# A change to a kernel

A Trainium2 kernel in raw Bass. Each change is traced through the code before it is run; then its result is given, and at the end why.

## The inputs

From the reference program:

~~~python
D_MODEL = 2048
BATCH = 1
SEQ = 256
DEPTH = 1
DEC_BATCH = 8
DEC_SEQ = 1
PAST_LEN = 1024
PAGE_SIZE = 128
D_MIX = D_MODEL
D_ATT = D_MIX // 2
HD_ATT = 64
H_ATT = D_ATT // HD_ATT
DIL_PATTERNS = ((128, 1), (512, 4), (2048, 16))
WIN_MAX = max(w for w, _ in DIL_PATTERNS)
ATT_BLOCK = max(w // d for w, d in DIL_PATTERNS)
D_GLA_V = D_MIX - D_ATT
H_GLA = 4
D_GLA_K = D_GLA_V // 2
DK_GLA = D_GLA_K // H_GLA
DV_GLA = D_GLA_V // H_GLA
GATE_RANK = 16
GATE_TAU = 16.0
GLA_CHUNK = 64
D_FF = ((8 * D_MODEL // 3 + 255) // 256) * 256
NORM_EPS = 1e-6
PROJ_SIZES = (D_ATT, D_ATT, D_ATT, D_GLA_K, D_GLA_K, D_GLA_V, D_GLA_V, GATE_RANK)
D_PROJ = sum(PROJ_SIZES)
kernel_name = "hymba_dilated_gla_macaron_step"
_drawn_inputs = setup_inputs
def setup_inputs(seed: int = 0) -> dict:
    key = jax.random.key(seed)
    ks = jax.random.split(key, 24)
    f32 = jnp.float32
    WB = min(WIN_MAX, PAST_LEN)
    nrm = lambda k, shape, s: jax.random.normal(k, shape, f32) * s
    gain = lambda k, shape: 1.0 + 0.02 * jax.random.normal(k, shape, f32)
    return {
        "x_prompt": nrm(ks[0], (BATCH, SEQ, D_MODEL), 1.0),
        "x_sample": nrm(ks[1], (DEC_BATCH, DEC_SEQ, D_MODEL), 1.0),
        "cache_att_k": nrm(ks[2], (DEPTH, DEC_BATCH, WB, H_ATT, HD_ATT), 1.0),
        "cache_att_v": nrm(ks[3], (DEPTH, DEC_BATCH, WB, H_ATT, HD_ATT), 1.0),
        "state_gla": nrm(ks[4], (DEPTH, DEC_BATCH, H_GLA, DK_GLA, DV_GLA), 2.0),
        "g_ffn1": gain(ks[5], (DEPTH, D_MODEL)),
        "w_ffn1_in": nrm(ks[6], (DEPTH, D_MODEL, 2 * D_FF), D_MODEL ** -0.5),
        "w_ffn1_out": nrm(ks[7], (DEPTH, D_FF, D_MODEL), D_FF ** -0.5),
        "g_mix": gain(ks[8], (DEPTH, D_MODEL)),
        "w_in": nrm(ks[9], (DEPTH, D_MODEL, D_PROJ), D_MODEL ** -0.5),
        "w_gate2": nrm(ks[10], (DEPTH, GATE_RANK, D_GLA_K), GATE_RANK ** -0.5),
        "b_gate2": nrm(ks[11], (DEPTH, D_GLA_K), 0.1),
        "g_att_out": gain(ks[12], (DEPTH, D_ATT)),
        "g_gla_out": gain(ks[13], (DEPTH, DV_GLA)),
        "w_out": nrm(ks[14], (DEPTH, D_MIX, D_MODEL), D_MIX ** -0.5),
        "g_ffn2": gain(ks[15], (DEPTH, D_MODEL)),
        "w_ffn2_in": nrm(ks[16], (DEPTH, D_MODEL, 2 * D_FF), D_MODEL ** -0.5),
        "w_ffn2_out": nrm(ks[17], (DEPTH, D_FF, D_MODEL), D_FF ** -0.5),
        "g_final": gain(ks[18], (D_MODEL,)),
    }
def setup_inputs(seed=0):
    import zlib
    import numpy as np
    out = dict(_drawn_inputs(seed))
    spreads = {}
    factors = {'g_ffn1': 4.832, 'g_att_out': 5.309, 'g_gla_out': 7.575, 'g_ffn2': 8.0, 'g_final': 2.838}
    for name, (base, spread) in spreads.items():
        noise = np.random.default_rng([zlib.crc32(name.encode()), seed]).standard_normal(out[name].shape)
        drawn = base * np.exp(spread * noise) if base else spread * noise
        out[name] = __import__('jax').numpy.asarray(drawn.astype(out[name].dtype))
    for name, factor in factors.items():
        out[name] = (out[name] * factor).astype(out[name].dtype)
    return out
~~~

## The kernel

This version passes the check below. Parts that the changes do not touch are left out, as marked.

~~~python
import math
from contextlib import ExitStack
import concourse.bass as bass
from concourse import mybir
F32 = mybir.dt.float32
F32R = mybir.dt.float32r
U8 = mybir.dt.uint8
ACT = mybir.ActivationFunctionType
ALU = mybir.AluOpType
AX_X = mybir.AxisListType.X
P = 128
D = 2048
KT = D // P
TP, TS = 256, 8
T = TP + TS
D_FF = 5632
FT = D_FF // P
D_ATT, H_ATT, HD = 1024, 16, 64
AT_T = D_ATT // P
H_GLA, DK, DV = 4, 128, 256
D_GK, D_GV = H_GLA * DK, H_GLA * DV
RANK = 16
TAU = 16.0
# ... lines 24 to 34 left out
CK_T, CN_T = 2, 4
CW = CN_T * P
FI_BLOCKS = D_FF // CW
FI_BODY = 2 * KT // CK_T
# ... lines 39 to 53 left out
    for half in ("gla", "att"):
# ... lines 55 to 63 left out
    before, n = {}, 0
# ... lines 65 to 184 left out
def layer_step(nc, x_prompt, x_sample, cache_k, cache_v, state, g_ffn1, w1_in, w1_out, g_mix, w_in,
# ... lines 186 to 190 left out
    with ExitStack() as ctx:
        base = (nc.sbuf_base + 63) // 64 * 64
        ctx.enter_context(nc.sbuf_tensor("arena", [P, (212800 - 64) // 4], F32))
# ... lines 194 to 204 left out
        xh, xl = sb("xh", [KT, T], F32R), sb("xl", [KT, T], F32R)
        raw = sb("raw", [RING, CK_T, CW])
        wh, wl = sb("wh", [RING, CK_T, CW], F32R), sb("wl", [RING, CK_T, CW], F32R)
        ident = sb("ident", [P])
        ones = sb("ones", [4, 1])
        eps = sb("eps", [1])
# ... lines 211 to 214 left out
        all_gains = sb("all_gains", [4 * KT + AT_T + DV // P])
        gains = all_gains[:, 0:4 * KT].rearrange("p (n k) -> p n k", k=KT)
# ... lines 217 to 221 left out
        tiny = sb("tiny", [64])
# ... lines 223 to 229 left out
        xn = at("xn", u_at, [2, D])
        xns = at("xns", u_at + 2 * D * 4, [P])
        gain_rows = at("gain_rows", u_at + 3 * D * 4, [P])
# ... lines 233 to 252 left out
        sfin = at("sfin", work + 2 * 4096, [H_GLA, DV])
# ... lines 254 to 257 left out
        mult, mask = sb("mult", [3 * P]), sb("mask", [3 * P])
# ... lines 259 to 261 left out
        prod = at("prod", u_at + (4 * AT_T + 2 * H_GLA + AT_T) * T * 4, [448])
        smult = at("smult", u_at + (4 * AT_T + 2 * H_GLA + AT_T) * T * 4 + 1792, [257])
        rows = at("rows", s_start, [2, 512])
        rows_s = at("rows_s", s_start + 4096, [2, 512])
        sqg = at("sqg", u_at + 3 * AT_T * T * 4, [H_GLA, T])
        rstdg = at("rstdg", u_at + (3 * AT_T + H_GLA) * T * 4, [H_GLA, T])
        gh = at("gh", u_at + 3 * AT_T * T * 4, [AT_T, T], F32R)
        gl = at("gl", u_at + (4 * AT_T + 2 * H_GLA) * T * 4, [AT_T, T], F32R)
        ath = at("ath", u_at + AT_T * T * 4, [AT_T, T], F32R)
        atl = at("atl", u_at + 2 * AT_T * T * 4, [AT_T, T], F32R)
        yn = at("yn", KT * T * 4, [2, D])
        yns = at("yns", KT * T * 4 + 2 * D * 4, [P])
        xst = at("xst", KT * T * 4 + 2 * D * 4 + P * 4, [KT, TS])
        sst = at("sst", KT * T * 4 + 2 * D * 4 + 2 * P * 4, [KT, TS])
        g0 = ctx.enter_context(nc.psum_tensor("g0", [P, 4, 512], F32))
        g1 = ctx.enter_context(nc.psum_tensor("g1", [P, 4, 512], F32))
        groups = (g0, g1)
        def sem(name):
            return ctx.enter_context(nc.semaphore(name))
        def sems(name, n):
            return [sem(f"{name}{i}") for i in range(n)]
        raw_full = sems("raw_full", RING)
        hi_done = sem("hi_done")
        lo_done = sem("lo_done")
        used = sem("used")
        ident_in, consts_in, sconst_in = sem("ident_in"), sem("consts_in"), sem("sconst_in")
        gains_in, gains_full, gains_new = sem("gains_in"), sem("gains_full"), sem("gains_new")
# ... lines 289 to 296 stand in the diff
        mean_full, root_new, rstd_new = sem("mean_full"), sem("root_new"), sem("rstd_new")
        gate_in, gate_silu = sem("gate_in"), sem("gate_silu")
        up_in, u_new = sem("up_in"), sem("u_new")
        uh_new, ul_new = sem("uh_new"), sem("ul_new")
        tiles = sem("tiles")
        proj_new = sem("proj_new")
        full = sems("bank_full", 4)
        free = sems("bank_free", 4)
        vec, act_own = sem("vec"), sem("act_own")
        misc, staged = sem("misc"), sem("staged")
        gate_l, a_exp = sem("gate_l"), sem("a_exp")
        dif_new, dec_new = sem("dif_new"), sem("dec_new")
        qk_new, kd_new = sem("qk_new"), sem("kd_new")
# ... lines 310 to 312 left out
        rows_out, rowss_out, van_out = sems("rows_out", 2), sems("rowss_out", 2), sem("van_out")
        st_in, st_out, kc_in = sems("st_in", 4), sems("st_out", 4), sems("kc_in", 4)
        bc_in = sems("bc_in", 2)
# ... lines 316 to 333 left out
        def filled(eng, step, arg, n=0):
            bank, k = USE[step, arg, n]
            eng.wait_ge(full[bank], k + 1)
            return g1[:, bank, :], free[bank]
        block = ctx.enter_context(nc.Block())
        @block.sync
        def _(sp):
            def load(c, slot, src, shape=None):
                sp.wait_ge(lo_done, c + 1)
# ... lines 343 to 346 left out
                sp.dma_start(dst, src).then_inc(raw_full[slot], 16)
            def rows_of(w, k, n, cols):
                return w[k * P:(k + n) * P, cols].rearrange("(t p) n -> p t n", p=P)
            def ffn_in(w, c0, loaded=0):
                def body(i, k0):
                    for k in range(k0, FI_BODY):
                        j, up = k % (FI_BODY // 2), k // (FI_BODY // 2)
                        load(FI_BODY * i + (c0 + k), (c0 + k) % RING,
                             rows_of(w, CK_T * j, CK_T, bass.ds(CW * i + up * D_FF, CW)))
                body(0, loaded)
                with sp.Fori(1, FI_BLOCKS) as i:
                    body(i, 0)
            def ffn_out_pairs(w, c0):
                with sp.Fori(0, FO_BLOCKS // 2) as i:
                    for k in range(2 * FO_CH):
                        b, j = k // FO_CH, k % FO_CH
                        load(2 * FO_CH * i + (c0 + k), (c0 + k) % RING,
                             rows_of(w, CK_T * j, CK_T, bass.ds(2 * CW * i + b * CW, CW)))
            def load_x(q):
                cols = slice(q * CW, (q + 1) * CW)
                src = x_prompt[0, :, cols].rearrange("(h p) d -> p h d", p=P)
                sp.dma_start(xn[:, :, cols], src).then_inc(x_in[q], 16)
            def load_first(c):
                load(FI1 + c, (FI1 + c) % RING, rows_of(w1_in[0], CK_T * c, CK_T, slice(0, CW)))
# ... lines 371 to 377 stand in the diff
            load_x(3)
            load_first(2)
            load_first(3)
            ffn_in(w1_in[0], FI1, loaded=4)
            ffn_out_pairs(w1_out[0], FO1)
            def load_state(b):
                if b < 4:
                    taken(sp, "state", 1)
                    taken(sp, "gla_out", H_GLA - 1)
                    taken(sp, "level_out", len(LEVELS), 1)
                else:
                    sp.wait_ge(st_out[b % 4], 16)
                    taken(sp, "rec_out", b - 4)
                sp.dma_start(stream[:, b % 4, :].rearrange("p (h v) -> p h v", h=H_GLA),
                             state[0, b].rearrange("h k v -> k h v")).then_inc(st_in[b % 4], 16)
            def load_v_row(b):
                if b < 2:
                    sp.wait_ge(rowss_out[0], 16)
                else:
                    sp.wait_ge(st_new, b - 1)
                sp.dma_start(bcast[:, b % 2, :], rows_v[b:b + 1, :].to_broadcast([P, D_GV])).then_inc(bc_in[b % 2], 16)
            def load_cache(cache, b):
                rows_of = cache[0, b].rearrange("r h d -> r (h d)")
                one, two = (2 * b) % 4, (2 * b + 1) % 4
                sp.dma_start(stream[:, one, :], rows_of[PAST - P:PAST, :]).then_inc(kc_in[one], 16)
                sp.dma_start(stream[0:96, two, :], rows_of[512:896:4, :]).then_inc(kc_in[two], 16)
                sp.dma_start(stream[96:128, two, :], rows_of[0:512:16, :]).then_inc(kc_in[two], 16)
            def load_k(b):
                if b < 2:
                    for t in range(2):
                        sp.wait_ge(st_out[2 * b + t], 32)
                        taken(sp, "rec_out", 4 + 2 * b + t)
                    sp.wait_ge(st_new, TS - 1 + b)
                    for i, (name, _) in enumerate(S_ROWS):
                        if name == "qa":
                            sp.wait_ge(rowss_out[i % 2], 16 * (i // 2 + 1))
                else:
                    sp.wait_ge(sc_new, 2 * (b - 1))
                load_cache(cache_k, b)
                if b >= 2:
                    sp.wait_ge(prod_new, 2 * (b - 1))
                sp.dma_start(bcast[:, b % 2, :], rows_q[b:b + 1, :].to_broadcast([P, D_ATT])).then_inc(bc_in[b % 2], 16)
            def load_v(b):
                if b < 2:
                    sp.wait_ge(sc_new, 2 * TS - 2 + 2 * b)
                else:
                    sp.wait_ge(v_used, b - 1)
                load_cache(cache_v, b)
            for n, (kind, m, j, _) in enumerate(CHUNKS):
# ... lines 427 to 430 left out
                elif kind == "lr":
                    load(c, c % RING, rows_of(w_in[0], KT // 2 * j, KT // 2, slice(CLR, CLR + RANK)),
                         (KT // 2, RANK))
                else:
                    k0 = (AT_T if kind == "gla" else 0) + CK_T * j
                    load(c, c % RING, rows_of(w_out[0], k0, CK_T, slice(m * CW, (m + 1) * CW)))
# ... lines 437 to 447 left out
            for n in range(4):
                half, cols = n // 2, slice(768 * (n % 2), 768 * (n % 2) + 768)
                sp.wait_ge(y_new, n + 1)
                sp.dma_start(y_p[0, half * P:(half + 1) * P, cols], yn[:, half, cols]).then_inc(y_out, 16)
            sp.wait_ge(fin_rows, FO_BLOCKS + 2)
            sp.dma_start(y_s[:, 0, :].rearrange("b (k c) -> k b c", c=P), yns[:, :]).then_inc(y_out, 16)
            sp.wait_ge(y_out, 16 * 7)
        @block.tensor
        def _(pe):
            def multiply(c, slot, rhs, out, first, last, before=None, tile_sems=False):
                pe.wait_ge(lo_done, c + (RING + 1))
                for n in range(CN_T):
                    if before:
                        before(n)
                    for k in range(CK_T):
                        a, b = rhs(k)
                        hi = wh[:, slot, k, n * P:(n + 1) * P]
                        lo = wl[:, slot, k, n * P:(n + 1) * P]
                        pe.matmul(out(n), hi, a, start=first and k == 0, stop=False)
                        pe.matmul(out(n), hi, b, start=False, stop=False)
                        mm = pe.matmul(out(n), lo, a, start=False, stop=last and k == CK_T - 1)
                    if tile_sems and n < CN_T - 1:
                        mm.then_inc(tiles, 1)
                mm.then_inc(used, 1)
            def mean(nth, done):
                pe.wait_ge(ssq_new, 4 * nth)
                pe.wait_ge(consts_in, 16)
                pe.matmul(g1[:, 0, 0:T], ones[:, 1, :].to_broadcast([P, P]), ssq[:, 0, :], start=True, stop=False)
                pe.matmul(g1[:, 0, 0:T], ones[:, 1, :].to_broadcast([P, P]), ssq[:, 1, :], start=False,
# ... lines 477 to 494 stand in the diff
                        if k == FI_BODY // 2:
                            if first:
# ... lines 497 to 503 stand in the diff
                                 lambda n: groups[up][:, n, 0:T], j == 0, j == KT // CK_T - 1,
                                 final_read if k == 0 and first and nth else None)
                body(0, True)
                with pe.Fori(1, FI_BLOCKS) as i:
                    body(i, False)
            def ffn_out_chunk(nth, c, q, j, slot):
                if j % 2 == 0:
                    pe.wait_ge(ul_new, FI_BLOCKS * nth + j // 2 + 1)
                multiply(c, slot, lambda t: (uh[:, CK_T * j + t, :], ul[:, CK_T * j + t, :]),
# ... lines 513 to 537 stand in the diff
                if j == 0:
                    pe.wait_ge((gate_in, up_in)[q % 2], FI_BLOCKS)
                    pe.wait_ge(x_new, q + 3)
                ffn_out_chunk(0, FO1 + k, q, j, (FO1 + k) % RING)
            def fill(step, arg, n=0):
                bank, k = USE[step, arg, n]
                if k:
                    pe.wait_ge(free[bank], k)
                else:
                    pe.wait_ge(x_new, 8)
                return g1[:, bank, :], full[bank]
            NAT = {"vg": 0, "va": 1, "ka": 2, "qa": 3}
            def nat(name, half, grp):
# ... lines 551 to 553 left out
                if half == 2:
                    i = S_ROWS.index((name, grp))
                    pe.wait_ge(staged, i + 1)
                    pe.transpose(out[0:AT_T * TS, 0:P], rows_s[:, i % 2, P:P + AT_T * TS], ident[:, :]).then_inc(done, 1)
                    return
                for t in range(4):
                    mm = pe.transpose(out[:, t * P:(t + 1) * P], proj[name][:, 4 * grp + t, half * P:(half + 1) * P],
                                      ident[:, :])
                mm.then_inc(done, 1)
            def gate(_):
# ... lines 564 to 570 left out
                for h in range(H_GLA):
                    mm = pe.matmul(out[:, h * TS:(h + 1) * TS], wg2[0:RANK + 1, h * DK:(h + 1) * DK],
                                   lowr[0:RANK + 1, TP:T], start=True, stop=True)
                mm.then_inc(done, 1)
            def cumulate(pair):
                out, done = fill("cum", pair)
# ... lines 577 to 579 left out
                for i in range(2):
# ... lines 581 to 583 left out
                    mm = pe.matmul(o[:, P:TP], la[:, 1, h], cumw[:, 0:P], start=False, stop=True,
                                   skip_group_check=True)
                mm.then_inc(done, 1)
            def level_out(n):
                if n < len(LEVELS):
                    pe.wait_ge(qk_new, n + 1)
                for half in range(2):
                    out, done = fill("level_out", n, half)
                    tok = slice(half * P, (half + 1) * P)
                    for i in range(2 if n == 0 else H_GLA):
# ... lines 594 to 600 left out
                        mm = pe.matmul(out[:, i * P:(i + 1) * P], k, q, start=True, stop=True,
                                       skip_group_check=True)
                    mm.then_inc(done, 1)
            def gla_out(h):
# ... lines 605 to 610 left out
                for t in range(2):
# ... lines 612 to 615 left out
                    mm = pe.matmul(o[:, P:TP], vgn[:, 1, v], am[:, h, TP:3 * P], start=False, stop=True,
                                   skip_group_check=True)
                mm.then_inc(done, 1)
            def kd_nat(half):
                out, done = fill("kd_nat", half)
                pe.wait_ge(kd_new, 1)
                for h in range(H_GLA):
                    mm = pe.transpose(out[:, h * P:(h + 1) * P], qe[:, h, half * P:(half + 1) * P],
                                      ident[:, :])
                mm.then_inc(done, 1)
            def state_(pair):
# ... lines 627 to 629 left out
                for i in range(2):
                    h = 2 * pair + i
                    for half in range(2):
                        mm = pe.matmul(out[:, i * DV:(i + 1) * DV], kdn[:, half, h * DK:(h + 1) * DK],
                                       vgn[:, half, h * DV:(h + 1) * DV], start=half == 0, stop=half == 1,
                                       skip_group_check=True)
                mm.then_inc(done, 1)
            def rec_out(b):
                out, done = fill("rec_out", b)
                pe.wait_ge(st_new, b + 1)
                for h in range(H_GLA):
                    for t in range(2):
                        mm = pe.matmul(out[:, 2 * h + t:2 * h + t + 1],
# ... lines 643 to 645 left out
                mm.then_inc(done, 1)
# ... lines 647 to 655 left out
            def probs_t(h):
                out, done = fill("probs_t", h)
                pe.wait_ge(p_new, h + 1)
                for i in range(3):
                    mm = pe.transpose(out[:, i * P:(i + 1) * P], sm[:, h % 2, i * P:(i + 1) * P], ident[:, :])
                mm.then_inc(done, 1)
# ... lines 662 to 692 left out
            def s_value(b):
                pe.wait_ge(weighted, 3 * b + 3)
                for f in range(AT_T):
                    mm = pe.matmul(held["out"][:, f, b:b + 1], stream[:, (2 * b) % 4, f * P:(f + 1) * P],
                                   ones[:, 0, :], start=True, stop=True, skip_group_check=True)
                if b < TS - 1:
                    mm.then_inc(v_used, 1)
                else:
                    mm.then_inc(held["done"], 1)
            def mean_att(_):
                out, done = fill("mean_att", 0)
                pe.wait_ge(asq_new, AT_T + 1)
# ... lines 705 to 714 left out
            for n, (kind, m, j, last) in enumerate(CHUNKS):
                c = MIX + n
                if kind == "lr":
# ... lines 718 to 720 left out
                    for t in range(KT // 2):
# ... lines 722 to 726 left out
                        mm = pe.matmul(lr_out[:, 0:T], lo, xh[:, kt, :], start=False, stop=kt == KT - 1)
                    mm.then_inc(used, 1)
# ... lines 729 to 731 left out
                else:
# ... lines 733 to 743 left out
                    if kind == "in":
                        if m == 0 and j % 2 == 0:
                            pe.wait_ge(xl_new, 4 + j // 2 + 1)
                        rhs = lambda t, j=j: (xh[:, CK_T * j + t, :], xl[:, CK_T * j + t, :])
                        first = j == 0
# ... lines 749 to 751 left out
                    else:
                        pe.wait_ge(atl_new, AT_T + 1)
# ... lines 754 to 798 left out
            def turn_out(q):
                pe.wait_ge(fin_g, q + 1)
                g = groups[q % 2]
                for half in range(2):
                    for n in range(4):
                        mm = pe.transpose(g[:, half, n * P:(n + 1) * P], x[:, 4 * q + n, half * P:(half + 1) * P],
                                          ident[:, :])
                mm.then_inc(fin_turned, 1)
# ... lines 807 to 822 left out
            for t in range(CN_T):
                pe.wait_ge(fin_sq, t + 1)
                for half in range(2):
                    mm = pe.matmul(row_sum(half), s_buf[:, t, half * P:(half + 1) * P], ones[:, 1, :],
                                   start=False, stop=t == CN_T - 1, skip_group_check=True)
                    if t == CN_T - 1:
                        mm.then_inc(fmean_full, 1)
            pe.wait_ge(fin_rows, FO_BLOCKS - 1)
            for t in range(CN_T):
                pe.wait_ge(fin_g, FO_BLOCKS + t)
                for half in range(2):
                    mm = pe.transpose(g0[:, half, t * P:(t + 1) * P], t_buf[:, t, half * P:(half + 1) * P], ident[:, :])
            mm.then_inc(fin_turned, 1)
# ... lines 836 to 839 left out
            pe.transpose(g1[:, 1, 0:P], xst[:, :, :].rearrange("p k b -> p (k b)"), ident[:, :]).then_inc(smean_full, 1)
        @block.scalar
        def _(act):
            def split(c, slot, loads, narrow=False):
# ... lines 844 to 846 left out
                if narrow:
                    src = src.rearrange("p a b -> p (a b)")[:, 0:KT // 2 * RANK].rearrange(
                        "p (a b) -> p a b", b=RANK)
                    dst = dst.rearrange("p a b -> p (a b)").rearrange("p (a b) -> p a b", b=P)[:, :, 0:RANK]
                act.activation(dst, src, ACT.Copy).then_inc(hi_done, 1)
            def split_at(c):
                n = c - MIX
                split(c, c % RING, c // RING + 1, 0 <= n < len(CHUNKS) and CHUNKS[n][0] == "lr")
            def x_high(nth, q, gain, dyn=False):
                act.wait_ge(x_new, nth + 1)
                x_high_only(q, gain, dyn)
                act.activation(s_buf[:, :, :], x[:, bass.ds(4 * q, 4), :], ACT.Square).then_inc(sq_new, 1)
            def x_high_only(q, gain, dyn=False):
                if dyn:
                    act.sem_inc(misc, 1)
                for n in range(4):
                    a = act.activation(xh[:, bass.ds(4 * q + n, 1), :], x[:, bass.ds(4 * q + n, 1), :], ACT.Copy,
                                       scale=gains[:, gain, bass.ds(4 * q + n, 1)])
                a.then_inc(xh_new, 1)
            def mean_root():
                return act.activation(root[:, :], g1[:, 0, 0:T], ACT.Sqrt, bias=eps[:, 0:1])
            def ffn_in(nth, c0):
                def body(i, first):
                    for k in range(FI_BODY):
                        c = FI_BODY * i + (c0 + k + 3)
                        split(c, (c0 + k + 3) % RING, FI_BODY // RING * i + ((c0 + k + 3) // RING + 1))
                        if first and nth == 0:
                            rest_of_x(k)
                        if first and k == 7:
                            act.wait_ge(mean_full, 1 + nth)
                            mean_root().then_inc(root_new, 1)
                        if k == 8:
                            act.wait_ge(gate_in, i + (FI_BLOCKS * nth + 1))
                            act.activation(s_buf[:, :, :], s_buf[:, :, :], ACT.Silu).then_inc(gate_silu, 1)
                        if k == FI_BODY - 1:
                            act.wait_ge(u_new, i + (FI_BLOCKS * nth + 1))
                            act.sem_inc(misc, 1)
                            act.activation(uh[:, bass.ds(4 * i, 4), :], t_buf[:, :, :], ACT.Copy).then_inc(uh_new, 1)
                body(0, True)
                with act.Fori(1, FI_BLOCKS) as i:
                    body(i, False)
            act.dma_start(ident[:, :], c_ident).then_inc(ident_in, 16)
            n = 0
            for g in (g_ffn1[0], g_mix[0], g_ffn2[0], g_final, g_att[0], g_gla[0]):
# ... lines 891 to 925 stand in the diff
                for k in range(2 * FO_CH):
                    c = 2 * FO_CH * i + (FO1 + k + 3)
                    split(c, (FO1 + k + 3) % RING, 2 * FO_CH // RING * i + ((FO1 + k + 3) // RING + 1))
                    if k % FO_CH == FO_CH - 1:
                        b = k // FO_CH
                        x_high(2 * i + (4 + b), 2 * i + b, 1, dyn=True)
            n_k, n_s = [0], [0]
            def nat(name, half, grp):
                bank, done = filled(act, "nat", (name, half, grp))
                turn = USE["nat", (name, half, grp), 0]
                cols = slice(512 * grp, 512 * grp + 512)
                if half < 2 and name in ("vg", "va"):
# ... lines 938 to 943 left out
                else:
# ... lines 945 to 947 left out
                    dst = rows_s[0:AT_T * TS, r, 0:P]
                src = bank[0:AT_T * TS, 0:P] if half == 2 else bank[:, 0:512]
                act.activation(dst, src, ACT.Copy).then_inc(done, 1)
# ... lines 951 to 960 left out
                else:
                    heads = slice(8 * grp, 8 * grp + 8)
# ... lines 963 to 969 left out
            def stage(name):
# ... lines 971 to 977 left out
                act.activation(dst, proj[name][:, :, TP:T], ACT.Copy).then_inc(staged, 1)
            def gate(_):
# ... lines 980 to 986 left out
                for half, dst in enumerate(parts):
                    act.wait_ge(act_own, half + 1)
                    act.activation(dst, dst, ACT.Exp, scale=-1.0).then_inc(act_own, 1)
# ... lines 990 to 993 left out
                act.activation(a_s[:, :, :].rearrange("p h b -> p (h b)"), tiny[:, 0:H_GLA * TS], ACT.Exp,
                               scale=1.0 / TAU).then_inc(a_exp, 1)
            def cumulate(pair):
                bank, done = filled(act, "cum", pair)
                act.activation(cum[:, 2 * pair:2 * pair + 2, :].rearrange("p a b -> p (a b)"), bank,
                               ACT.Copy).then_inc(done, 1)
# ... lines 1000 to 1005 left out
            def level_add(n):
                if n == 0:
                    act.wait_ge(cleared, 5)
                    for pair in range(2):
                        bank, done = filled(act, "level_out", 0, pair)
                        act.activation(am[:, 2 * pair:2 * pair + 2, P:TP],
                                       bank[:, 0:2 * P].rearrange("p (h t) -> p h t", h=2),
                                       ACT.Copy).then_inc(done, 1)
            def gla_out(h):
                bank, done = filled(act, "gla_out", h)
                taken(act, "nat", ("vg", 2, 1))
                act.activation(og[:, 2 * h:2 * h + 2, 0:TP], bank.rearrange("p (a t) -> p a t", a=2),
                               ACT.Copy).then_inc(done, 1)
            def kdecay_dif(_):
                act.wait_ge(dif_new, len(LEVELS) + 1)
                act.activation(dif[:, :, :], dif[:, :, :], ACT.Exp, scale=-1.0).then_inc(dec_new, 1)
            def kd_nat(half):
                bank, done = filled(act, "kd_nat", half)
                act.activation(kdn[:, half, :], bank, ACT.Copy).then_inc(done, 1)
            def state_(pair):
                bank, done = filled(act, "state", pair)
                act.wait_ge(kd_new, 1)
                act.activation(sfin[:, 2 * pair:2 * pair + 2, :].rearrange("p a b -> p (a b)"), bank,
                               ACT.Copy).then_inc(done, 1)
# ... lines 1030 to 1036 left out
            def rec_out(b):
                bank, done = filled(act, "rec_out", b)
                act.activation(og[:, :, TP + b], bank[:, 0:2 * H_GLA], ACT.Copy).then_inc(done, 1)
# ... lines 1040 to 1042 left out
            def exp(h):
# ... lines 1044 to 1047 left out
                act.activation(two, two, ACT.Exp, scale=HD ** -0.5, bias=tiny[:, t0 + 3:t0 + 4],
                               accum_out=tiny[:, t0 + 5:t0 + 6]).then_inc(e_new, 1)
            def probs_t(h):
# ... lines 1051 to 1056 left out
                act.activation(pt[:, :], bank[:, 0:3 * P], ACT.Copy).then_inc(done, 1)
            def values(h):
                bank, done = filled(act, "values", h)
                r = slice(HD * (h % 2), HD * (h % 2) + HD)
                act.activation(proj["qa"][r, h // 2, 0:TP], bank[r, 0:TP], ACT.Copy).then_inc(done, 1)
# ... lines 1062 to 1067 left out
            def s_scores(_):
                bank, done = filled(act, "s_scores", 0)
                act.wait_ge(smax_new, 1)
                act.activation(sm_s[:, :], bank[:, 0:TP + 1], ACT.Exp, scale=HD ** -0.5,
                               bias=tiny[:, 17:18]).then_inc(done, 1)
            def s_probs(_):
                bank, done = filled(act, "s_probs", 0)
                act.activation(pt_s[:, :, :, :].rearrange("p t h b -> p (t h b)"), bank[:, 0:TP], ACT.Copy)
                act.activation(prod[:, 256:384], bank[:, TP:TP + P], ACT.Copy).then_inc(done, 1)
            def att_split_s(_):
                act.wait_ge(oatts_new, 1)
                act.wait_ge(asq_new, AT_T)
# ... lines 1080 to 1083 left out
            def mean_att(_):
                bank, done = filled(act, "mean_att", 0)
                act.activation(asq[:, :], bank[:, 0:T], ACT.Sqrt, bias=eps[:, 0:1]).then_inc(done, 1)
# ... lines 1087 to 1093 left out
            def gla_mean(h):
                bank, done = filled(act, "gla_mean", h)
                act.wait_ge(gss_new, H_GLA)
                act.activation(rstdg[:, h, :], bank[:, 0:T], ACT.Sqrt, bias=eps[:, 0:1]).then_inc(done, 1)
# ... lines 1098 to 1100 left out
            def gla_split(g):
                act.wait_ge(og_new, g + 1)
                for t in range(4):
                    a = act.activation(gh[:, 4 * g + t, :], og[:, 4 * g + t, :], ACT.Copy,
                                       scale=ggla[:, t % 2:t % 2 + 1])
# ... lines 1106 to 1192 left out
            for t in range(CN_T):
                act.wait_ge(fin_x, t + 1)
                act.activation(s_buf[:, t, :], x[:, KT - CN_T + t, :], ACT.Square).then_inc(fin_sq, 1)
            for half in range(2):
                act.wait_ge(fmean_full, half + 1)
                act.activation(tiny[:, half:half + 1], g0[:, 3 - half, 0:1], ACT.Sqrt,
                               bias=eps[:, 0:1]).then_inc(froot, 1)
            act.wait_ge(fin_turned, FO_BLOCKS)
            cols = slice(512 * (FO_BLOCKS - 1), 512 * FO_BLOCKS)
            for half in range(2):
                act.wait_ge(frstd, half + 1)
                act.activation(yn[:, half, cols], g0[:, half, :], ACT.Copy,
                               scale=tiny[:, 4 + half:5 + half]).then_inc(fin_rows, 1)
# ... lines 1206 to 1208 left out
            act.activation(tiny[:, 2:3], g1[:, 0, 0:1], ACT.Sqrt, bias=eps[:, 0:1]).then_inc(froot, 1)
            act.wait_ge(frstd, 3)
            act.activation(yns[:, :], g1[:, 1, 0:P], ACT.Copy, scale=tiny[:, 6:7]).then_inc(fin_rows, 1)
        @block.vector
        def _(dve):
            def low(c, slot, narrow=False):
# ... lines 1215 to 1221 left out
                dve.tensor_tensor(dst, src, h.bitcast(F32), ALU.subtract).then_inc(lo_done, 1)
            def low_at(c):
                n = c - MIX
                low(c, c % RING, 0 <= n < len(CHUNKS) and CHUNKS[n][0] == "lr")
# ... lines 1226 to 1230 left out
            def update(q, grp, c_end):
                dve.wait_ge(used, c_end + (1 + RING))
                xq = x[:, bass.ds(4 * q, 4), :]
                dve.scalar_tensor_tensor(out=xq, in0=groups[grp][:, :, 0:T], scalar=0.5, in1=xq,
                                         op0=ALU.mult, op1=ALU.add).then_inc(x_new, 1)
            def add_squares(nth):
                dve.wait_ge(sq_new, nth + 1)
                if type(nth) is not int or nth:
                    dve.wait_ge(ssq_new, nth)
                dve.tensor_tensor(t_buf[:, 0:2, :], s_buf[:, 0:2, :], s_buf[:, 2:4, :], ALU.add).then_inc(sq_part, 1)
                dve.wait_ge(sq_part, nth + 1)
                dve.tensor_tensor(ssq[:, :, :], ssq[:, :, :], t_buf[:, 0:2, :], ALU.add).then_inc(ssq_new, 1)
            def x_low(nth, q, gain, sums=True):
                dve.wait_ge(xh_new, nth + 1)
                for n in range(4):
                    t = bass.ds(4 * q + n, 1)
                    a = dve.scalar_tensor_tensor(out=xl[:, t, :], in0=x[:, t, :], scalar=gains[:, gain, t],
                                                 in1=xh[:, t, :].bitcast(F32), op0=ALU.mult, op1=ALU.subtract)
                a.then_inc(xl_new, 1)
                if sums:
                    add_squares(nth)
            def clear_squares():
                link(dve.memset(ssq[:, :, :], 0.0))
            def factor(nth):
                dve.reciprocal(rstd[:, :], root[:, :]).then_inc(rstd_new, 1)
                dve.wait_ge(rstd_new, nth)
            def wide(v, n=4):
                return v.unsqueeze(1).to_broadcast([P, n, T])
            def ffn_in(nth, c0):
                def body(i, first):
                    for k in range(FI_BODY):
                        low(FI_BODY * i + (c0 + k + 3), (c0 + k + 3) % RING)
                        if first and nth == 0:
                            rest_of_x(k)
                        if k == 7:
                            if first:
                                dve.wait_ge(root_new, 1 + nth)
                                factor(1 + 2 * nth)
                                clear_squares()
                            dve.wait_ge(used, FI_BODY * i + (c0 + FI_BODY // 2 + RING))
                            dve.tensor_tensor(s_buf[:, :, :], g0[:, :, 0:T], wide(rstd[:, :]),
                                              ALU.mult).then_inc(gate_in, 1)
                        if k == FI_BODY - 1:
                            dve.wait_ge(used, FI_BODY * i + (c0 + FI_BODY + RING))
                            if not first:
                                dve.wait_ge(uh_new, i + FI_BLOCKS * nth)
                            dve.tensor_tensor(t_buf[:, :, :], g1[:, :, 0:T], wide(rstd[:, :]),
                                              ALU.mult).then_inc(up_in, 1)
                            dve.wait_ge(up_in, i + (FI_BLOCKS * nth + 1))
                            dve.wait_ge(gate_silu, i + (FI_BLOCKS * nth + 1))
                            dve.tensor_tensor(t_buf[:, :, :], t_buf[:, :, :], s_buf[:, :, :],
                                              ALU.mult).then_inc(u_new, 1)
                            dve.wait_ge(u_new, i + (FI_BLOCKS * nth + 1))
                            dve.wait_ge(uh_new, i + (FI_BLOCKS * nth + 1))
                            dve.tensor_tensor(ul[:, bass.ds(4 * i, 4), :], t_buf[:, :, :],
                                              uh[:, bass.ds(4 * i, 4), :].bitcast(F32),
                                              ALU.subtract).then_inc(ul_new, 1)
                body(0, True)
                with dve.Fori(1, FI_BLOCKS) as i:
# ... lines 1290 to 1321 stand in the diff
                for k in range(2 * FO_CH):
                    low(2 * FO_CH * i + (FO1 + k + 3), (FO1 + k + 3) % RING)
                    if k % FO_CH == FO_CH - 1:
                        b = k // FO_CH
                        update(2 * i + b, b, 2 * FO_CH * i + (FO1 + k))
                        x_low(2 * i + (4 + b), 2 * i + b, 1)
            def take_group(m, last_c):
                dve.wait_ge(used, last_c + 1 + RING)
                dve.tensor_tensor(t_buf[:, :, :], groups[m % 2][:, :, 0:T], wide(asq[:, :]),
                                  ALU.mult).then_inc(att_taken, 1)
                dve.wait_ge(att_taken, m + 1)
                xq = x[:, 4 * m:4 * m + 4, :]
                dve.tensor_tensor(xq, t_buf[:, :, :], xq, ALU.add).then_inc(x_new, 1)
            def take_tiles(kind, m, last_c, some):
                b0 = TILES_BEFORE[kind, m]
                sent = b0 // CN_T * (CN_T - 1)
                for t in some:
# ... lines 1339 to 1342 left out
                    src = g0[:, t, 0:T]
                    if kind == "in":
                        _, name, t0 = BLOCKS[m]
                        dst = proj[name][:, t0 + t, :]
                        if name == "qg":
                            a = dve.scalar_tensor_tensor(out=dst, in0=src, scalar=DK ** -0.5, in1=rstd[:, :],
                                                         op0=ALU.mult, op1=ALU.mult)
                        else:
                            a = dve.tensor_tensor(dst, src, rstd[:, :], ALU.mult)
# ... lines 1352 to 1355 left out
            def lowrank(_):
                bank, done = filled(dve, "lowrank", 0)
                dve.wait_ge(cleared, 5)
                dve.tensor_tensor(lowr[0:RANK, :], bank[0:RANK, 0:T], rstd[0:RANK, :], ALU.mult).then_inc(done, 1)
            def gate(_):
                for half in range(3):
# ... lines 1362 to 1366 left out
                    dve.scalar_tensor_tensor(out=dst, in0=bank[:, 0:w], scalar=0.0, in1=l, op0=ALU.min,
                                             op1=ALU.subtract).then_inc(done, 1)
            def level_dif(n):
# ... lines 1370 to 1379 left out
                dve.tensor_tensor(d, c, c[:, :, w - 1:w].to_broadcast([P, nb, 2 * w]),
                                  ALU.subtract).then_inc(dif_new, 1)
# ... lines 1382 to 1401 left out
            def kdecay_dif(_):
                dve.wait_ge(qk_new, len(LEVELS))
                dve.tensor_tensor(dif[:, :, :], cum[:, :, :],
                                  cum[:, :, TP - 1:TP].to_broadcast([P, H_GLA, TP]),
                                  ALU.subtract).then_inc(dif_new, 1)
            def kdecay_mul(_):
# ... lines 1408 to 1410 left out
                dve.tensor_tensor(qe[:, :, :], proj["kg"][:, :, 0:TP], dif[:, :, :], ALU.mult).then_inc(kd_new, 1)
# ... lines 1412 to 1426 left out
            def score(h):
# ... lines 1428 to 1436 left out
                dve.tensor_tensor_reduce(sm[:, h % 2, two], bank[:, two], mask[:, two], 1.0, NEG, ALU.add,
                                         ALU.max, tiny[:, t0 + 1:t0 + 2]).then_inc(done, 1)
                taken(dve, "score", h)
                dve.tensor_scalar(tiny[:, t0 + 2:t0 + 4], tiny[:, t0:t0 + 2], -HD ** -0.5, None,
                                  ALU.mult).then_inc(masked, 1)
            def norm(h):
# ... lines 1443 to 1446 left out
                dve.tensor_scalar(two, two, tiny[:, t0 + 7:t0 + 8], None, ALU.mult).then_inc(p_new, 1)
            def att_split(f):
# ... lines 1449 to 1451 left out
                dve.scalar_tensor_tensor(out=atl[:, f, 0:TP], in0=proj["qa"][:, f, 0:TP], scalar=gatt[:, f:f + 1],
                                         in1=ath[:, f, 0:TP].bitcast(F32), op0=ALU.mult,
                                         op1=ALU.subtract).then_inc(atl_new, 1)
# ... lines 1455 to 1473 left out
            def s_scores(_):
                bank, _ = filled(dve, "s_scores", 0)
                link(dve.tensor_reduce(tiny[:, 16:17], bank[:, 0:TP + 1], AX_X, ALU.max))
                dve.tensor_scalar(tiny[:, 17:18], tiny[:, 16:17], -HD ** -0.5, None, ALU.mult).then_inc(smax_new, 1)
            def s_norm(_):
# ... lines 1479 to 1484 left out
                dve.tensor_scalar(prod[:, 128:256], ident[:, :], sm_s[:, TP:TP + 1], None,
                                  ALU.mult).then_inc(sp_new, 1)
# ... lines 1487 to 1502 left out
            def att_split_s(_):
                dve.wait_ge(ath_new, AT_T + 1)
# ... lines 1505 to 1518 left out
            def gla_mean(h):
# ... lines 1520 to 1522 left out
                dve.tensor_tensor(o, o, wide(rstdg[:, h, :], 2), ALU.mult).then_inc(grstd_new, 1)
            def gla_gate(g):
# ... lines 1525 to 1527 left out
                dve.tensor_tensor(o, o, rg[:, 4 * g:4 * g + 4, :], ALU.mult).then_inc(og_new, 1)
# ... lines 1529 to 1705 left out
def shape_constants():
    import numpy as np
    ident = np.eye(P, dtype=np.float32)
# ... lines 1709 to 1716 left out
    mult = np.zeros((P, 3 * P), np.float32)
# ... lines 1718 to 1726 left out
    return [ident, ones, cum.astype(np.float32), level, mult, mask, np.tile(smult, (P, 1))]
# ... lines 1728 to 1744 left out
~~~

## The check

Each version is built for the chip and then run in the instruction-level simulator with its race detector on. The run must end, and the outputs must be finite and agree with the reference within bounds. A version can fail by a data race, a semaphore race, a deadlock, NaN or inf, wrong values, a read of memory that it has not written, or a refusal by the build. The simulator fills memory that was never written with NaN and refuses most reads of bytes that still belong to an earlier tile.

## Change 1, to the kernel above

~~~diff
--- before.py
+++ after.py
@@ -289,8 +289,9 @@
         glac_in, attc_in, wg2_in = sem("glac_in"), sem("attc_in"), sem("wg2_in")
         eps_set, cleared = sem("eps_set"), sem("cleared")
         x_in, xs_in = sems("x_in", KT // 4), sem("xs_in")
-        x_turned, xs_turned, xs_new = sem("x_turned"), sem("xs_turned"), sem("xs_new")
-        x_even, x_odd = sem("x_even"), sem("x_odd")
+        x_turned, xs_turned, xs_new = sems("x_turned", KT // 4), sem("xs_turned"), sem("xs_new")
+        x_copied = sems("x_copied", KT // 4)
+        xh_two, xl_two = sem("xh_two"), sem("xl_two")
         x_new = sem("x_new")
         xh_new, xl_new = sem("xh_new"), sem("xl_new")
         sq_new, sq_part, ssq_new = sem("sq_new"), sem("sq_part"), sem("ssq_new")
@@ -371,7 +372,6 @@
             load_x(0)
             sp.dma_start(xns[:, :], x_sample[:, 0, :].rearrange("b (k c) -> k b c", c=P)).then_inc(xs_in, 16)
             load_x(1)
-            sp.wait_ge(gains_in, 16 * 6)
             load_first(0)
             load_x(2)
             load_first(1)
@@ -477,18 +477,29 @@
                           stop=True).then_inc(done, 1)
             def final_read(n):
                 pe.wait_ge(att_taken, FO_BLOCKS - 1)
+            def turn_x(q, g, c0):
+                pe.wait_ge(x_in[q], 16)
+                for n in range(4):
+                    f = slice((4 * q + n) * P, (4 * q + n + 1) * P)
+                    for half in range(2):
+                        mm = pe.transpose(g[:, n, c0 + half * P:c0 + (half + 1) * P], xn[:, half, f], ident[:, :])
+                mm.then_inc(x_turned[q], 1)
             def ffn_in(nth, c0):
                 def body(i, first):
                     for k in range(FI_BODY):
                         j, up = k % (FI_BODY // 2), k // (FI_BODY // 2)
                         if k == 0 and not first:
                             pe.wait_ge(gate_in, i + FI_BLOCKS * nth)
-                        if k == 0 and first:
-                            if nth == 0:
-                                pe.wait_ge(x_even, 2)
+                        if k == 0 and first and nth == 0:
+                            pe.wait_ge(x_copied[0], 1)
+                            pe.wait_ge(xl_two, 1)
+                        if k == 1 and first and nth == 0:
+                            pe.wait_ge(x_copied[2], 1)
+                            turn_x(3, g1, 0)
+                            pe.wait_ge(xl_new, 1)
                         if first and k == 6:
                             if nth == 0:
-                                pe.wait_ge(x_odd, 2)
+                                pe.wait_ge(x_copied[3], 1)
                             else:
                                 pe.wait_ge(att_taken, FO_BLOCKS)
                             mean(1 + 2 * nth, mean_full)
@@ -497,7 +508,7 @@
                                 pe.wait_ge(root_new, 1 + nth)
                             else:
                                 pe.wait_ge(up_in, i + FI_BLOCKS * nth)
-                        if first and not up and j % 2 == 0:
+                        if first and not up and j % 2 == 0 and (nth or j):
                             pe.wait_ge(xl_new, 8 * nth + j // 2 + 1)
                         multiply(FI_BODY * i + (c0 + k), (c0 + k) % RING,
                                  lambda t: (xh[:, CK_T * j + t, :], xl[:, CK_T * j + t, :]),
@@ -513,25 +524,16 @@
                          lambda n: groups[q % 2][:, n, 0:T], j == 0, j == FO_CH - 1,
                          tile_sems=nth == 1 and q == FO_BLOCKS - 1 and j == FO_CH - 1)
             pe.wait_ge(ident_in, 16)
-            for q in range(KT // 4):
-                if q >= 2:
-                    pe.wait_ge((x_even, x_odd)[q % 2], 1)
-                if q == 1:
-                    pe.wait_ge(gains_in, 16 * 6)
-                    n_g = 4 * KT + AT_T + DV // P
-                    pe.transpose(g1[:, 3, 0:n_g], gain_rows[0:n_g, :], ident[0:n_g, 0:n_g]).then_inc(gains_full, 1)
-                    pe.wait_ge(gains_new, 1)
-                    pe.wait_ge(xs_new, 1)
-                pe.wait_ge(x_in[q], 16)
-                for n in range(4):
-                    f = slice((4 * q + n) * P, (4 * q + n + 1) * P)
-                    g = groups[q % 2]
-                    for half in range(2):
-                        mm = pe.transpose(g[:, n, half * P:(half + 1) * P], xn[:, half, f], ident[:, :])
-                mm.then_inc(x_turned, 1)
-                if q == 0:
-                    pe.wait_ge(xs_in, 16)
-                    pe.transpose(g1[:, 2, 0:P], xns[:, :], ident[:, :]).then_inc(xs_turned, 1)
+            turn_x(0, g0, 0)
+            pe.wait_ge(xs_in, 16)
+            pe.transpose(g1[:, 2, 0:P], xns[:, :], ident[:, :]).then_inc(xs_turned, 1)
+            pe.wait_ge(gains_in, 16 * 6)
+            n_g = 4 * KT + AT_T + DV // P
+            pe.transpose(g1[:, 3, 0:n_g], gain_rows[0:n_g, :], ident[0:n_g, 0:n_g]).then_inc(gains_full, 1)
+            pe.wait_ge(xs_new, 1)
+            pe.wait_ge(gains_new, 1)
+            turn_x(1, g1, 0)
+            turn_x(2, g1, TP)
             ffn_in(0, FI1)
             for k in range(FO_BLOCKS * FO_CH):
                 q, j = k // FO_CH, k % FO_CH
@@ -891,35 +893,37 @@
                 k = g.shape[0] // P
                 act.dma_start(gain_rows[n:n + k, :], g.rearrange("(k p) -> k p", p=P)).then_inc(gains_in, 16)
                 n += k
-            act.wait_ge(gains_new, 1)
             act.wait_ge(eps_set, 1)
-            def copy_x(q):
-                act.wait_ge(x_turned, q + 1)
-                act.activation(x[:, 4 * q:4 * q + 4, 0:TP], groups[q % 2][:, :, 0:TP], ACT.Copy).then_inc(x_even, 1)
+            act.activation(tiny[:, 0:1], eps[:, 0:1], ACT.Copy)
+            def copy_x(q, g, c0):
+                act.wait_ge(x_turned[q], 1)
+                act.activation(x[:, 4 * q:4 * q + 4, 0:TP], g[:, :, c0:c0 + TP], ACT.Copy).then_inc(x_copied[q], 1)
             def square(q):
                 if q:
                     act.wait_ge(sq_part, q)
                 act.activation(s_buf[:, :, :], x[:, 4 * q:4 * q + 4, :], ACT.Square).then_inc(sq_new, 1)
-            copy_x(0)
-            act.wait_ge(x_even, 1)
+            copy_x(0, g0, 0)
+            act.wait_ge(x_copied[0], 1)
             act.wait_ge(xs_new, 1)
-            x_high_only(0, 0)
-            split_at(0)
-            split_at(1)
-            copy_x(2)
-            act.wait_ge(x_odd, 1)
+            act.wait_ge(gains_new, 1)
+            for pair, done in ((0, xh_two), (1, xh_new)):
+                for n in (2 * pair, 2 * pair + 1):
+                    a = act.activation(xh[:, n, :], x[:, n, :], ACT.Copy, scale=gains[:, 0, n:n + 1])
+                a.then_inc(done, 1)
+                split_at(pair)
+            act.wait_ge(x_turned[2], 1)
+            copy_x(1, g1, 0)
+            act.wait_ge(x_copied[1], 1)
             x_high_only(1, 0)
-            square(0)
             split_at(2)
-            act.wait_ge(x_even, 2)
+            act.wait_ge(x_copied[2], 1)
             x_high_only(2, 0)
-            square(1)
             def rest_of_x(k):
-                if k == 0:
-                    act.wait_ge(x_odd, 2)
+                if k == 1:
+                    act.wait_ge(x_copied[3], 1)
                     x_high_only(3, 0)
-                elif k <= 2:
-                    square(k + 1)
+                if k <= 3:
+                    square(k)
             ffn_in(0, FI1)
             act.wait_ge(uh_new, FI_BLOCKS)
             with act.Fori(0, FO_BLOCKS // 2) as i:
@@ -1290,32 +1294,37 @@
                     body(i, False)
             dve.memset(eps[:, :], EPS).then_inc(eps_set, 1)
             dve.sem_inc(lo_done, RING)
+            clear_squares()
             dve.wait_ge(xs_turned, 1)
             dve.tensor_copy(x[:, :, TP:T], g1[:, 2, 0:P].rearrange("p (k b) -> p k b", b=TS)).then_inc(xs_new, 1)
             dve.wait_ge(gains_full, 1)
             dve.tensor_copy(all_gains[:, :], g1[:, 3, 0:4 * KT + AT_T + DV // P]).then_inc(gains_new, 1)
             dve.wait_ge(gains_new, 1)
-            clear_squares()
-            def copy_x(q):
-                dve.wait_ge(x_turned, q + 1)
-                dve.tensor_copy(x[:, 4 * q:4 * q + 4, 0:TP], groups[q % 2][:, :, 0:TP]).then_inc(x_odd, 1)
-            copy_x(1)
-            x_low(0, 0, 0, sums=False)
-            low_at(0)
-            low_at(1)
-            copy_x(3)
+            def copy_x(q, g, c0):
+                dve.wait_ge(x_turned[q], 1)
+                dve.tensor_copy(x[:, 4 * q:4 * q + 4, 0:TP], g[:, :, c0:c0 + TP]).then_inc(x_copied[q], 1)
+            for pair, ready, done in ((0, xh_two, xl_two), (1, xh_new, xl_new)):
+                dve.wait_ge(ready, 1)
+                for n in (2 * pair, 2 * pair + 1):
+                    a = dve.scalar_tensor_tensor(out=xl[:, n, :], in0=x[:, n, :], scalar=gains[:, 0, n:n + 1],
+                                                 in1=xh[:, n, :].bitcast(F32), op0=ALU.mult, op1=ALU.subtract)
+                a.then_inc(done, 1)
+                low_at(pair)
+            dve.wait_ge(x_copied[1], 1)
+            copy_x(2, g1, TP)
             x_low(1, 1, 0, sums=False)
-            add_squares(0)
             low_at(2)
             x_low(2, 2, 0, sums=False)
             def rest_of_x(k):
                 if k == 0:
-                    add_squares(1)
-                    dve.wait_ge(x_odd, 2)
+                    copy_x(3, g1, 0)
+                elif k == 1:
+                    add_squares(0)
+                    dve.wait_ge(x_copied[3], 1)
                     x_low(3, 3, 0, sums=False)
-                elif k <= 2:
-                    add_squares(k + 1)
-                    if k == 2:
+                elif k <= 4:
+                    add_squares(k - 1)
+                    if k == 4:
                         dve.sem_inc(x_new, 4)
             ffn_in(0, FI1)
             with dve.Fori(0, FO_BLOCKS // 2) as i:
~~~

### Trace

1. Hunks in order.
- Semaphores: `x_turned` becomes four, `x_even`/`x_odd` give way to `x_copied[0..3]`; `xh_two`, `xl_two` are new.
- SP: drops `sp.wait_ge(gains_in, 16 * 6)` before `load_first(0)`.
- PE `ffn_in`: new `turn_x`; waits at k = 0, 1, 6; `turn_x(3, g1, 0)` at k = 1.
- PE: the `xl_new` wait is skipped for nth = 0, j = 0.
- PE prologue: q0 to `g0[:, n, 0:256]`, xns to g1 bank 2, gains to g1 bank 3, q1 to `g1[:, n, 0:256]`, q2 to `g1[:, n, 256:512]`.
- ACT: drops the early `gains_new` wait, adds a write of `tiny[:, 0:1]`, splits xh of q0 into pairs, copies q0 and q1, moves the squares to k = 0..3.
- DVE: `clear_squares` earlier, xl of q0 in pairs, copies q2 and q3, `add_squares` at k = 1..4.

2. SP. The removed wait guarded no shared bytes: `load_first` writes `raw`, the gain DMAs write `gain_rows`. `load` keeps `sp.wait_ge(lo_done, c + 1)`, met for c = 0..3 by `sem_inc(lo_done, RING)` if RING ≥ 4; RING is left out and this part is unchanged. `gains_in` is still waited for at its full 96 by PE. Each `x_in[q]` serves one DMA.

3. PSUM banks. The Trainium skill, "PSUM — Partial Sum Buffer", states that two engines on one bank and quadrant at once collide, even on disjoint columns and even read against read. Each of `g0`, `g1` is [128, 4, 512] fp32, so each n is one 2 KiB bank.
- g0: PE q0 transposes, `x_turned[0]`, ACT `copy_x(0)`, `x_copied[0]`, PE waits at k = 0 before `multiply` writes g0.
- g1 bank 2: DVE reads xns after `xs_turned`. PE may meanwhile write bank 3, a different bank. DVE reads bank 3 after `gains_full`.
- `turn_x(1, g1, 0)` follows `xs_new` ≥ 1 and `gains_new` ≥ 1, so both DVE reads are complete.
- Can ACT read q1 while PE writes q2 into the upper half of the same banks? `act.wait_ge(x_turned[2], 1)` precedes `copy_x(1, g1, 0)`. The increment sits on the last transpose, and "TensorE: Matmul & The Clock Gate" states that matmuls start and end in program order. Closed.
- ACT reading q1 against DVE reading q2: `dve.wait_ge(x_copied[1], 1)` precedes `copy_x(2, g1, TP)`.
- `turn_x(3, g1, 0)` overwrites columns 0:256: it follows `x_copied[2]`, whose DVE copy itself followed `x_copied[1]`. Both readers are done.
- DVE `copy_x(3)` waits on `x_turned[3]`; PE then writes only g0 until k = 6, where `x_copied[3]` precedes `mean` into g1 bank 0. The up matmuls at k = 8 come later still.
Columns for q2: 256 + half·128, ending at 512, inside the bank.

4. xh/xl counts. FI_BODY = 16, chunk j reads tiles 2j, 2j+1. ACT: `xh_two` after tiles 0,1; `xh_new` = 1 after tiles 2,3, then 2, 3, 4 after q1, q2, q3. DVE: `xl_two` after tiles 0,1, `xl_new` = 1 after 2,3, then 2, 3, 4; `x_low(nth)` waits `xh_new` ≥ nth+1 = 2, 3, 4. PE: j = 0 waits `xl_two`, j = 1 waits `xl_new` ≥ 1, j = 2, 4, 6 wait 2, 3, 4. Totals stay 4, so the later constants `4 + j // 2 + 1` and `8 * nth` agree.

5. Who wrote x before each read? ACT q0: `x_copied[0]`, `xs_new`, `gains_new` waited. q1, q2, q3: `x_copied[q]` waited before `x_high_only`. DVE tiles 0..3: ordered through `xh_two`/`xh_new`, issued by ACT after those waits. DVE q1: explicit `x_copied[1]`. DVE q2: own write, read after `xh_new` ≥ 3, which ACT raises only after `x_copied[2]`. DVE q3: explicit wait. `square(k)` at k = 0..3 reads q = k, each after its `x_copied` wait (q3 waited at k = 1).

6. Deadlock walk, FI1 = 0 as `split_at(0)` and `low_at(0)` imply. `multiply(c)` needs `lo_done` ≥ c + RING + 1, i.e. low(c). Lines 844–846 and 1215–1221, the waits of `split` and `low`, are left out; the initial credit of `used` is left out too, and `c_end + (1 + RING)` shows an offset of RING. From `sp.wait_ge(lo_done, c + 1)`, chunk c loads after low(c − RING).
- PE k = 0: needs ACT copy 0, DVE pair 0, low(0). None needs PE beyond the prologue.
- PE k = 1: needs `x_copied[2]`: DVE after low(1) and `x_copied[1]`; ACT after split(1) and `x_turned[2]`, raised in the prologue. `x_in[3]` is issued after `load_first(1)`.
- DVE k = 0: low(3), then `x_turned[3]`. PE reaches it after multiply(0) and `x_copied[2]`, and what these need of DVE is earlier than low(3).
- ACT k = 1: split(4), then `x_copied[3]`, from DVE k = 0, which needs only split(3). With slot reuse, split(4) needs multiply(0), already done.
- Squares: square(0) at ACT k = 0; DVE k = 1 low(4), `add_squares(0)`, then `x_low(3)` needs `xh_new` = 4 from ACT k = 1, issued before `square(1)` waits on `sq_part` ≥ 1. ACT k = 2 needs `sq_part` ≥ 2 from DVE k = 2, after low(5), after split(5) at the head of ACT k = 2. ACT k = 3 likewise with split(6).
- DVE k = 4: low(7), `add_squares(3)`, `ssq_new` = 4. PE k = 6 `mean` waits for it before multiply(6). low(7) and split(7) need slot 7 − RING released, multiply(3) for RING = 4, at most multiply(4) for RING = 3; these precede k = 6. multiply(4) needs `xl_new` = 3, and multiply(6) `xl_new` = 4 from DVE k = 1.
- ACT k = 7 waits `mean_full` after split(10), which needs multiply(6), issued after `mean`. No cycle appears.

7. Square buffers. `s_buf` rewrite by `square(q)` waits `sq_part` ≥ q. `t_buf[:, 0:2]` rewrite waits `ssq_new` ≥ nth. The k = 7 DVE write of `s_buf` follows `add_squares(3)`'s `sq_part` wait. `clear_squares` still precedes `add_squares(0)`; `link` is left out. Is `xn` at `u_at` overwritten before the later `turn_x(3)` reads it? The first `uh` write is at k = 15, behind PE results that follow that transpose. The placement of `s_buf`, `t_buf`, `ssq` is left out; the printed arena names are allocated apart from `u_at`, and the earlier version used these buffers during the same prologue.

8. The new `act.activation(tiny[:, 0:1], eps[:, 0:1], ACT.Copy)`. Its input is ordered by `eps_set`. It carries no increment. ACT next runs `copy_x(0)` and waits for `x_copied[0]`; the PSUM page states the ScalarE queue is strict FIFO, and later users of `tiny` on other engines sit behind many ACT increments. No value from it is read before being rewritten in the printed lines.

9. `sem_inc(x_new, 4)` moves from k = 2 to k = 4, with the same total, before any `update`. Five more semaphores net; the total cannot be formed from the printed lines.

10. Weighing. No printed line shows an unordered access, a changed count or a cycle. The riskiest new access is ACT's read of g1 columns 0:256 beside q2 in the same banks, closed by `act.wait_ge(x_turned[2], 1)` and `dve.wait_ge(x_copied[1], 1)`. The remaining doubt lies in the unprinted placements and the unsignalled `tiny` write. The version is expected to pass.

Verdict before the run: it passes the check (chance of passing: 80 in 100).

### Result

The version passed the check. It also gave the right result on a Trainium2 chip.

## Why change 1 passed

A near version failed with a data race:

~~~text
PsumBankConflict: PSUM bank conflict (core 0): Activation READ(g0) and the earlier PE WRITE(g0) both use PSUM bank 2, partitions 0-31, and nothing orders them: the earlier instruction is PE instruction #9 and engine Activation is only synchronized with PE instructions through #8.
Prior Instruction I-1601 :  PE Matmult wait:S[xs_in]>=16 out=[dt.float32@g0_set+1280:[[2048, 128], [1, 128]]] in=[dt.float32@ident_55_set:[[128, 128], [1, 128]], dt.float32@xns_73_set:[[128, 128], [1, 128]]] start_tensor_calc=True stop_tensor_calc=True is_transpose=True tile_size=(128, 128) tile_position=(0, 0)  update:S[xs_turned]++1
[cut]
~~~

From that version to this one (the hunks that bear on the fault; 3 others are left out):

~~~diff
--- before.py
+++ after.py
@@ -530,8 +527,10 @@
             turn_x(0, g0, 0)
             pe.wait_ge(xs_in, 16)
-            pe.transpose(g0[:, 2, TP:TP + P], xns[:, :], ident[:, :]).then_inc(xs_turned, 1)
+            pe.transpose(g1[:, 2, 0:P], xns[:, :], ident[:, :]).then_inc(xs_turned, 1)
             pe.wait_ge(gains_in, 16 * 6)
             n_g = 4 * KT + AT_T + DV // P
-            pe.transpose(g0[:, 3, TP:TP + n_g], gain_rows[0:n_g, :], ident[0:n_g, 0:n_g]).then_inc(gains_full, 1)
+            pe.transpose(g1[:, 3, 0:n_g], gain_rows[0:n_g, :], ident[0:n_g, 0:n_g]).then_inc(gains_full, 1)
+            pe.wait_ge(xs_new, 1)
+            pe.wait_ge(gains_new, 1)
             turn_x(1, g1, 0)
             turn_x(2, g1, TP)
@@ -1297,7 +1297,7 @@
             clear_squares()
             dve.wait_ge(xs_turned, 1)
-            dve.tensor_copy(x[:, :, TP:T], g0[:, 2, TP:TP + P].rearrange("p (k b) -> p k b", b=TS)).then_inc(xs_new, 1)
+            dve.tensor_copy(x[:, :, TP:T], g1[:, 2, 0:P].rearrange("p (k b) -> p k b", b=TS)).then_inc(xs_new, 1)
             dve.wait_ge(gains_full, 1)
-            dve.tensor_copy(all_gains[:, :], g0[:, 3, TP:TP + 4 * KT + AT_T + DV // P]).then_inc(gains_new, 1)
+            dve.tensor_copy(all_gains[:, :], g1[:, 3, 0:4 * KT + AT_T + DV // P]).then_inc(gains_new, 1)
             dve.wait_ge(gains_new, 1)
             def copy_x(q, g, c0):
~~~

The rule comes from the Trainium skill, "PSUM — Partial Sum Buffer": two engines must not use one bank and quadrant at once, even on disjoint columns.

The tightest place is the prologue. ACT's `copy_x(0, g0, 0)` reads columns 0:256 of all four `g0` banks after only `x_turned[0]`, raised by the last of the 8 transposes of `turn_x(0, g0, 0)`, while PE runs on.

The near version sent PE's next instruction, the `xns` transpose, to `g0[:, 2, TP:TP + P]`. The message shows it at `g0_set+1280`, which is 2·512 + 256: bank 2, column 256. It is PE instruction #9, and Activation is synchronized only through #8. The reader is likely that `copy_x(0, g0, 0)`. The columns are disjoint but the bank is shared. The gains transpose into `g0` bank 3 has the same form (not run on its own).

The passing version writes `g1[:, 2, 0:P]` and `g1[:, 3, 0:n_g]`, so PE leaves `g0` alone until `pe.wait_ge(x_copied[0], 1)`. The move puts those two results where q1 lands, so `pe.wait_ge(xs_new, 1)` and `pe.wait_ge(gains_new, 1)` stand before `turn_x(1, g1, 0)`. Later sharing of `g1` between q1 and q2 is ordered by `act.wait_ge(x_turned[2], 1)` and `dve.wait_ge(x_copied[1], 1)`.

The trace in hindsight. The forecast was right. Step 3 decided it by ordering every prologue access per bank, though it did not single out that the `xns` and gains targets keep PE off `g0` during ACT's copy.

Step 9, "Five more semaphores net", is false: 3 become 4 + 4 + 2 = 10, seven more. Step 6, "needs only split(3)", is false: `copy_x(3, g1, 0)` also waits on `x_turned[3]`. Step 7, "the printed arena names are allocated apart from `u_at`", is false as written: `xn`, `xns`, `gain_rows`, `prod`, `smult`, `sqg`, `rstdg`, `gh`, `gl`, `ath` and `atl` are all placed at offsets from `u_at`.

Steps 2 and 6 rested on the unprinted RING and the waits of `split` and `low`. Step 7 rested on unprinted placements, and step 8 on unprinted rewrites of `tiny`. The passing check and the chip run show no failure from these.

To carry over. When a change packs several results into one PSUM tensor, list the banks each engine touches between a reader's wait and its completion increment. A PE write issued after the signalled instruction needs another bank or quadrant, or a wait that orders it with the read, on PE or on the reader as in `act.wait_ge(x_turned[2], 1)`, even on disjoint columns.
